# A change to a kernel

A Trainium2 kernel in raw Bass. Each change is traced through the code before it is run; then its result is given, and at the end why.

## The inputs

From the reference program:

~~~python
D_MODEL = 1024
BATCH = 1
SEQ = 256
DEPTH = 2
GRID_W = 64
CTX_LEN = 256
EPS = 1e-6
N_Q_HEADS = 8
N_KV_HEADS = 2
HEAD_DIM = 64
Q_PER_KV = N_Q_HEADS // N_KV_HEADS
ATTN_WIDTH = N_Q_HEADS * HEAD_DIM
KV_WIDTH = N_KV_HEADS * HEAD_DIM
Q_BLOCK = 128
ROPE_THETA = 10000.0
POOL_WINDOWS = (2, 4, 8, 16)
POOL_GROUP = 128
POOL_WIDTH = POOL_GROUP * len(POOL_WINDOWS)
SG_GROUPS = 4
SG_GROUP_WIDTH = 128
SG_CHUNK = 128
SG_WIDTH = SG_GROUPS * SG_GROUP_WIDTH
CONV_WIDTH = 512
CONV_K = 3
EVEN_IN = ATTN_WIDTH + 2 * KV_WIDTH + POOL_WIDTH
ODD_IN = 2 * SG_WIDTH + 3 * CONV_WIDTH
MIX_WIDTH = ATTN_WIDTH + POOL_WIDTH
N_GROUPS = 4
EXPERTS_PER_GROUP = 4
N_EXPERTS = N_GROUPS * EXPERTS_PER_GROUP
TOP_K = 2
D_EXPERT = 256
ROPE_THETA_2 = 500000.0
NEG_INF = -1e30
NORM_EPS = 1e-6
POS_OFFSET_MAX = 512
PARTIAL_ROT = HEAD_DIM // 4
N_BRANCH = 4
BRANCH_W = 4 * HEAD_DIM
D_FF = 4 * D_MODEL
MLA_HEADS = 4
MLA_NOPE = 64
MLA_ROPE = 32
MLA_V = 64
MLA_Q_LORA = 256
MLA_KV_LORA = 128
def setup_inputs(seed=0):
    out = dict(first_inputs(seed))
    for name, value in second_inputs(seed + 1).items():
        if name != "x":
            out[name + "_2"] = value
    return out
def setup_inputs(seed=0):
    import zlib
    import numpy as np
    out = dict(_drawn_inputs(seed))
    spreads = {}
    factors = {'q_gain': 6.211,
     'k_gain': 5.76,
     'sg_gain': 2.795,
     'router_g_b': 8.0,
     'router_e_b': 8.0,
     'norm1_g_2': 2.725,
     'mla_q_norm_g_2': 8.0,
     'mla_kv_norm_g_2': 8.0,
     'fox_f_bias_2': 3.177,
     'final_g_2': 2.725}
    for name, (base, spread) in spreads.items():
        noise = np.random.default_rng([zlib.crc32(name.encode()), seed]).standard_normal(out[name].shape)
        drawn = base * np.exp(spread * noise) if base else spread * noise
        out[name] = __import__('jax').numpy.asarray(drawn.astype(out[name].dtype))
    for name, factor in factors.items():
        out[name] = (out[name] * factor).astype(out[name].dtype)
    return out
~~~

## The kernel

This version passes the check below. Parts that the changes do not touch are left out, as marked.

~~~python
from contextlib import ExitStack
from itertools import chain
from concourse import mybir
from concourse.alu_op_type import AluOpType as ALU
F32 = mybir.dt.float32
I32 = mybir.dt.int32
ACT = mybir.ActivationFunctionType
AX = mybir.AxisListType.X
P = 128
EPS = 1e-6
NEG = -1e30
TWO_PI = 6.283185307179586
PIECE = 2048
NRAW = 4
NHL = 3
FIRST = 2
PE_PIECES = (4, 5, 6, 7)
VE_PIECES = (8, 9)
LATE = (10, 11)
F32R = mybir.dt.float32r
ZW = (312, 512, 512, 416, 512, 256)
CST = dict(ident=(0, 128), ones=(128, 128), tri=(256, 128), mask=(384, 256), cadd=(640, 30),
           cmul=(670, 30), ropc=(700, 128), rops=(828, 128), inv=(956, 28))
NCST = 984
COL = dict(n1a=(0, 16), n2a=(16, 16), n1b=(32, 16), n2b=(48, 16), modb=(64, 96), c=(160, 8),
           cc=(168, 8), ps=(176, 4), cw=(180, 12), sgw=(192, 512), plw=(704, 512),
           rw=(1216, 320), gq=(1536, 4), gkv=(1540, 2), pe=(1542, 128))
NCOL = 1670
ROW = dict(qkg=(0, 640), sgg=(640, 512), sgb=(1152, 512), rb=(1664, 40), fb=(1704, 8),
           fg=(1712, 1024), gb=(2736, 4096))
NROW = 6832
RKEEP = 1712
class Engine:
    def __init__(self, key, chained):
        self.key, self.chained, self.n, self.queue = key, chained, 0, []
    def do(self, fns, *after):
        fns = fns if isinstance(fns, list) else [fns]
        if self.chained and self.n:
            after = (*after, (self.key, self.n))
        self.n += 1
        self.queue.append((after, fns, self.key, 1))
        return (self.key, self.n)
    def dma(self, fn, key, count, *after):
        self.queue.append((after, [fn], key, 16))
        return (key, count)
def tokens(after):
    for t in after:
        if t is None:
            continue
        if callable(t):
            yield from tokens([t()])
        elif isinstance(t, (list, dict)):
            yield from tokens(list(t.values()) if isinstance(t, dict) else t)
        else:
            yield t
def replay(engine, unit, sems):
    seen = {}
    for after, fns, key, inc in engine.queue:
        need = {}
        for k, v in tokens(after):
            need[k] = max(need.get(k, 0), v)
        for k, v in need.items():
            if seen.get(k, 0) < v:
                unit.wait_ge(sems[k], v)
                seen[k] = v
# ... lines 66 to 70 left out
def build(nc, t_in, out, dbg=None):
    with ExitStack() as ctx:
        base = nc.sbuf_base + (-nc.sbuf_base) % 64
        arena = ctx.enter_context(nc.sbuf_tensor("arena", [P, 52500], F32))
        del arena
        where = [base]
        def at(name, off, *shape, dt=F32, parts=P):
            return nc.alloc_sbuf_tensor_at(name, [parts, *shape], dt, offset=off)
        def sb(name, *shape, dt=F32, parts=P):
            n = 1
            for d in shape:
                n *= d
            off = where[0]
            where[0] += 4 * n + (-4 * n) % 32
            return at(name, off, *shape, dt=dt, parts=parts)
        S = {}
# ... lines 87 to 97 left out
        S["x"] = sb("x", 2, 1024)
        S["xn"] = sb("xn", 2, 1024)
        S["s1"] = sb("s1", 1024)
        S["s2"] = sb("s2", 1024)
        S["grow"] = sb("grow", 2, 1024)
        S["acc"] = sb("acc", 2, 512)
        S["hT"] = sb("hT", 8, 256)
        S["raw"] = [sb(f"raw{i}", PIECE) for i in range(NRAW)]
# ... lines 106 to 128 left out
        S["ps"] = ctx.enter_context(nc.psum_tensor("ps", [P, 8, 512], F32))
        plan = emit(S, t_in, out, None, None)[0]
        _, engines, ndma = emit(S, t_in, out, plan, dbg)
        sems = {k: ctx.enter_context(nc.semaphore(f"s_{k}")) for k in
                ["pe", "ac", "ve", "po", "out", *[f"w{i}" for i in range(NRAW)],
                 *[f"d{i + 1}" for i in range(ndma)], *(["dbg"] if dbg else [])]}
        block = ctx.enter_context(nc.Block())
        @block.sync
        def _(e):
            replay(engines["sp"], e, sems)
            e.wait_ge(sems["out"], 32)
            if dbg:
                e.wait_ge(sems["dbg"], 16 * dbg.n)
        @block.tensor
        def _(e):
            replay(engines["pe"], e, sems)
        @block.scalar
        def _(e):
            replay(engines["ac"], e, sems)
        @block.vector
        def _(e):
            replay(engines["ve"], e, sems)
        @block.gpsimd
        def _(e):
            replay(engines["po"], e, sems)
def emit(S, t_in, out, plan, dbg):
    pe, ac, ve, po, sp = (Engine("pe", False), Engine("ac", True), Engine("ve", True),
                          Engine("po", True), Engine("sp", False))
    cst, col, row, mcol, sil, st, cadj, rt, lf, posi, tab16, x, xn, s1, s2, grow, acc, hT, z, big, ar, ps = (
        S[k] for k in ("cst", "col", "row", "mcol", "sil", "st", "cadj", "rt", "lf", "posi", "tab16", "x", "xn",
                       "s1", "s2", "grow", "acc", "hT", "z", "big", "ar", "ps"))
    H3, Y3 = (S["hTh"], S["hTl"]), (S["yTh"], S["yTl"])
    def C(name):
        a, n = CST[name]
        return cst[:, a:a + n]
    def K(name, a=0, n=None):
        b, m = COL[name]
        return col[:, b + a:b + (m if n is None else a + n)]
    def R(name, a=0, n=None):
        b, m = ROW[name]
        return row[:, b + a:b + (m if n is None else a + n)]
    bank_free = [[] for _ in range(8)]
    turn = dict(A=0, B=0)
    def take(pool):
        b = (0 if pool == "A" else 4) + turn[pool]
        turn[pool] = (turn[pool] + 1) % 4
        return b
    def take2():
        b = 0 if turn["A"] in (0, 3) else 2
        turn["A"] = (b + 2) % 4
        return b
    def mm(o, l, r, first, last):
        return lambda e: e.matmul(o, l, r, start=first, stop=last)
    def mm3(o, l, r, first, last):
        return [mm(o, l[0], r[0], first, False), mm(o, l[0], r[1], False, False), mm(o, l[1], r[0], False, last)]
    def tr(o, i, n=P):
        return lambda e: e.transpose(o, i, C("ident")[0:n, 0:n])
    def bc(ap, n, at=1):
        a = ap.unsqueeze(at)
        return a.broadcast_to([*a.shape[:at], n, *a.shape[at + 1:]])
    def TT(o, a, b, op):
        return lambda e: e.tensor_tensor(o, a, b, op)
    def TS(o, a, x1, x2, op0, op1=None):
        if op1 is None:
            return lambda e: e.tensor_scalar(o, a, x1, None, op0)
        return lambda e: e.tensor_scalar(o, a, x1, x2, op0, op1)
    def STT(o, a, s, b, op0, op1):
        return lambda e: e.scalar_tensor_tensor(out=o, in0=a, scalar=s, in1=b, op0=op0, op1=op1)
    def CP(o, a):
        return lambda e: e.tensor_copy(o, a)
    def AC(o, a, f=ACT.Copy, **kw):
        return lambda e: e.activation(o, a, f, **kw)
    def RED(o, i, op):
        return lambda e: e.tensor_reduce(o, i, AX, op)
    def ADDMAX(o, a, b, m):
        return lambda e: e.tensor_tensor_reduce(o, a, b, 1.0, -3e38, ALU.add, ALU.max, m)
    def RCP(o):
        return lambda e: e.reciprocal(o, o)
    def dump(name, ap, tok):
        if dbg is not None:
            dbg(name, ap, tok, sp)
    two = lambda a: a.rearrange("p (g n) -> p g n", g=2)
# ... lines 211 to 219 left out
    def chunk(n):
        if n not in chunks:
            c = chunks[n] = Chunk()
            c.free = c.pe = None
            c.ready = None
        return chunks[n]
    raw_no = {}
    def send_loads(upto):
        while state["dma"] < min(upto, len(noted) if plan is None else len(plan)):
# ... lines 229 to 241 left out
            c.landed = (f"w{r % NRAW}", 16 * (r // NRAW + 1))
            before = chunk(order[r - NRAW]) if r >= NRAW else None
            sp.dma(lambda e, c=c, src=src: e.dma_start(c.raw, src), *c.landed,
                   (lambda before=before: before.free) if before is not None else None)
    order = []
    def send_splits(n, most=NHL):
# ... lines 248 to 250 left out
        while state["split"] < len(items):
# ... lines 252 to 260 left out
            if m > n and r >= NRAW and chunk(order[r - NRAW]).free is None:
                break
            if not split and how is not None:
                if how[2] == 0 and acc_user(how[1] % 2) is None or accs == acc_limit[0] and m > n:
                    assert m > n
# ... lines 266 to 268 left out
            c = chunk(m)
            if not split:
                if how is not None:
                    c.free = [adaln_acc(c, *how)]
                continue
# ... lines 274 to 277 left out
            c.hi, c.lo = S["hi"][k][:, 0:w], S["lo"][k][:, 0:w]
            before = slot_user.get(k)
            slot_user[k] = c
            wait = (lambda before=before: before.pe) if before is not None else None
            th = ac.do(AC(c.hi, c.raw), c.landed, wait, hl_free[k])
            eng = po if how == "po" else ve
            tl = eng.do(TT(c.lo, c.raw, c.hi.bitcast(F32), ALU.subtract), th)
            c.ready = [th, tl]
            c.free = [th, tl]
    def load(src, parts=P, split=True, lo="ve"):
        noted.append((src, parts, split, lo if split else None))
        return loaded(split)
    def load_acc(src, how):
        noted.append((src, P, False, how))
        return loaded(False)
    def loaded(split):
        n = at_chunk[0]
        at_chunk[0] += 1
        send_loads(n + 1)
        send_splits(n)
        send_loads(n + 1 + NRAW)
        c = chunk(n)
        if not split:
            c.ready = [c.landed]
        return c
    def barrier():
        noted.append(None)
        assert state["split"] == at_chunk[0]
        at_chunk[0] += 1
        state["split"] = at_chunk[0]
        next_slot[0] = NHL - 1
        send_loads(at_chunk[0])
    def ahead(most):
        send_loads(at_chunk[0] + NRAW)
        send_splits(at_chunk[0], most)
    def used(c, t):
        c.pe = t
        if c.free is None or c.free_is_pe:
            c.free, c.free_is_pe = [t], True
    Chunk.free_is_pe = False
    ndma = 0
    def small(dst, src, *after):
        nonlocal ndma
        ndma += 1
        return sp.dma(lambda e: e.dma_start(dst, src), f"d{ndma}", 16, *after)
    zf = z[:, :, :].rearrange("p t n -> p (t n)")
    cx = zf[:, 0:2048].rearrange("p (t n) -> p t n", t=2)
    t_c = small(sil[:, :], t_in["colp"][:, 160:176])
    send_loads(2)
    t_cst = small(cst[:, :], t_in["cst"])
    send_loads(4)
    t_col = small(col[:, :], t_in["colp"])
    t_x = small(x[:, :, :], t_in["x"])
    t_cx = small(cx, t_in["ctx"])
    t = ac.do(AC(st[:, 0:16], sil[:, :], ACT.Exp, scale=-1.0), t_c)
    ve.do(TS(st[:, 0:16], st[:, 0:16], 1.0, None, ALU.add), t)
    ve.do(RCP(st[:, 0:16]))
    t_sil = ve.do(TT(sil[:, :], sil[:, :], st[:, 0:16], ALU.mult))
    acc_free = [None, None]
    acc_used, acc_last, acc_limit = {}, [None, None], [1]
    t_mcol, t_grow, t_gb = {}, {}, {}
    def acc_user(a):
        return acc_free[a] if acc_last[a] is None else acc_used.get(acc_last[a])
    def adaln_acc(c, l, piece, i, eng):
        a = piece % 2
        wv = kn(c.raw, 4)
        if i == 0:
            before, acc_last[a] = acc_user(a), (l, piece)
        if eng == "po":
            s = sil[:, 4 * i:4 * i + 4].unsqueeze(2).broadcast_to([P, 4, 512])
            po.do(TT(wv, wv, s, ALU.mult), c.landed, t_sil)
            po.do(TT(c.raw[:, 0:1024], c.raw[:, 0:1024], c.raw[:, 1024:2048], ALU.add))
            if i == 0:
                return po.do(TT(acc[:, a, :], wv[:, 0, :], wv[:, 1, :], ALU.add), before)
            po.do(TT(wv[:, 0, :], wv[:, 0, :], wv[:, 1, :], ALU.add))
            return po.do(TT(acc[:, a, :], acc[:, a, :], wv[:, 0, :], ALU.add))
        for k in range(4):
            s = sil[:, 4 * i + k:4 * i + k + 1]
            if i == k == 0:
                t = ve.do(TS(acc[:, a, :], wv[:, k, :], s, None, ALU.mult), c.landed, t_sil, before)
            else:
                t = ve.do(STT(acc[:, a, :], wv[:, k, :], s, acc[:, a, :], ALU.mult, ALU.add), c.landed)
        return t
    def part_of(piece):
        part, half = piece // 2, piece % 2
        return part, half, {0: 0, 1: 1, 3: 2, 4: 3}.get(part)
    def adaln_gate(l, piece, b, tp):
        part, half, _ = part_of(piece)
        g = 0 if part == 2 else 1
        dst = grow[:, g, 512 * half:512 * half + 512]
        tv = ve.do(TT(dst, dst, ps[:, b, :], ALU.add), tp, t_gb[(l, g)])
        bank_free[b] = [tv]
        t_grow[(l, g, half)] = tv
    def adaln_sum(l, piece, eng="ve"):
        part, half, j = part_of(piece)
        for i in range(2):
            c = load_acc(t_in["wmod"][l, piece, :, 2048 * i:2048 * i + 2048], (l, piece, i, eng))
        a, t = piece % 2, c.free
        def rest():
            b = take("B")
            if j is None:
                tp = pe.do([mm(ps[:, b, :], C("ones"), acc[:, a, :], True, True)], t, t_cst, bank_free[b])
                acc_used[(l, piece)] = tp
                adaln_gate(l, piece, b, tp)
            else:
                tp = pe.do([mm(ps[:, b, q:q + 1], acc[:, a, 128 * q:128 * q + 128], C("ones")[:, 0:1], True, True)
                            for q in range(4)], t, t_cst, bank_free[b])
                acc_used[(l, piece)] = tp
                m0 = 32 * l + 8 * j + 4 * half
                tv = ve.do(TT(mcol[:, m0:m0 + 4], ps[:, b, 0:4], K("modb", 48 * l + 8 * part + 4 * half, 4), ALU.add),
                           tp, t_col)
                bank_free[b] = [tv]
                t_mcol[(l, j)] = tv
        return rest
    def adaln_pe(l, piece, cdst=None):
        part, half, j = part_of(piece)
        sv = sil[:, :].rearrange("p (w k) -> p w k", w=2)
        b = take("B")
        for i in range(2):
            w = load(t_in["wmod"][l, piece, :, 2048 * i:2048 * i + 2048], split=False)
            wv = kn(w.raw, 4)
            fns = []
            for k in range(4):
                o = 4 * i + k
                if j is None:
                    fns.append(mm(ps[:, b, :], sil[:, o:o + 1].broadcast_to([P, P]), wv[:, k, :], o == 0, o == 7))
                else:
                    fns.append(mm(ps[0:2, b, :], sv[:, :, o], wv[:, k, :], o == 0, o == 7))
            tp = pe.do(fns, w.landed, t_sil, bank_free[b] if i == 0 else None)
            used(w, tp)
        a = piece % 2
        if j is not None:
            r2 = acc[0:2, a, :]
            ta = ac.do(AC(r2, ps[0:2, b, :]), tp, acc_free[a])
            bank_free[b] = [ta]
        def rest():
            if j is None:
                adaln_gate(l, piece, b, tp)
                return None
            b2 = take("B")
            acc_free[a] = pe.do([tr(ps[:, b2, 2 * q:2 * q + 2], r2[:, 128 * q:128 * q + 128], 2) for q in range(4)], ta,
                                t_cst, bank_free[b2])
            m0 = 32 * l + 8 * j + 4 * half
            bias = K("modb", 48 * l + 8 * part + 4 * half, 4)
            pv2 = ps[:, b2, 0:8].rearrange("p (q w) -> p q w", w=2)
            fns = [TT(mcol[:, m0:m0 + 4], pv2[:, :, 0], bias, ALU.add)]
            if cdst is not None:
                fns.append(TT(cdst, pv2[:, :, 1], bias, ALU.add))
            t_mcol[(l, j)] = t = ve.do(fns, acc_free[a], t_col)
            bank_free[b2] = [t]
            return t
        return rest
    def gate_bias(l, g, *free):
        n0 = 2736 + (2 * l + g) * 1024
        t_gb[(l, g)] = small(grow[:, g, :], t_in["rowp"][0:1, n0:n0 + 1024].broadcast_to([P, 1024]), *free)
    def rstd(dst, ss, inv_n, tmp, *after):
        ve.do(TS(ss, ss, inv_n, EPS, ALU.mult, ALU.add), *after)
        ve.do(TS(tmp.bitcast(I32), ss.bitcast(I32), 1, None, ALU.arith_shift_right))
        ve.do(TS(dst.bitcast(I32), tmp.bitcast(I32), -1.0, 1597463007.0, ALU.mult, ALU.add))
        for _ in range(3):
            ve.do(STT(tmp, dst, -0.5, dst, ALU.mult, ALU.mult))
            ve.do(TT(tmp, tmp, ss, ALU.mult))
            t = ve.do(STT(dst, tmp, 1.5, dst, ALU.add, ALU.mult))
        return t
    hT_free, xn_free, s1_free, s2_free = [], [], [], []
    def norm_stats(src, after, buf=s1, c0=0, *free):
        q = buf[:, 0:512]
        for h in range(2):
            for t in range(2):
                ta = ac.do(AC(q, src[:, t, 512 * h:512 * h + 512], ACT.Square,
                              accum_out=st[:, c0 + 2 * h + t:c0 + 2 * h + t + 1]),
                           after[2 * h + t] if isinstance(after, list) else after, *free)
        ss = st[:, c0:c0 + 2]
        ve.do(TT(ss, ss, st[:, c0 + 2:c0 + 4], ALU.add), ta)
        return st[:, c0 + 4:c0 + 6], rstd(st[:, c0 + 4:c0 + 6], ss, 1.0 / 1024, st[:, c0 + 6:c0 + 8])
    def norm_diag(src, after, buf=s1, c0=0, *free):
        r, t_r = norm_stats(src, after, buf, c0, *free)
        dg = buf[:, 512:768].rearrange("p (t n) -> p t n", t=2)
        return dg, ve.do([TS(dg[:, t, :], C("ident"), r[:, t:t + 1], None, ALU.mult) for t in range(2)], t_r, t_cst,
                         *free)
    def norm_T(src, diag, scale, shift, t_sc, f32, parts, *free):
        dg, t_d = diag
        res = {}
        for k in range(0, 8, 2):
            b = take("B")
# ... lines 463 to 477 left out
            ta = ac.do(AC(hi, f), tv, *free)
            tl = (po if k % 4 else ve).do(TT(lo, f, hi.bitcast(F32), ALU.subtract), ta, *free)
            res[k // 2] = [ta, tv, tl]
        s1_free[:] = [tp]
        return res
    def split_cols(f, parts, *after):
        th = ac.do(AC(parts[0], f), *after)
        tl = ve.do(TT(parts[1], f, parts[0].bitcast(F32), ALU.subtract), th, *after)
        return [th, tl]
    def pair(t, k):
        return t[k // 2] if isinstance(t, dict) else t
    def cond_scale(l, which, norm, dst):
        sc = mcol[:, 32 * l + 16 * which + 8:32 * l + 16 * which + 16]
        return ve.do(STT(dst, sc, 1.0, norm, ALU.add, ALU.mult), t_mcol[(l, 2 * which + 1)], t_col)
    def rows_of(src, wd, jobs, lo="ve", pool="B"):
        banks = [take(pool) for _ in jobs]
        for i in range(2):
# ... lines 495 to 503 left out
            used(w, toks[-1])
        return list(zip(banks, toks))
    def cols_of(src, hs, t_h, lo="ve"):
        w = load(src, lo=lo)
        wh, wl = kn(w.hi, 8), kn(w.lo, 8)
        b = take("B")
        for i in range(2):
            for k in range(8):
                tp = pe.do(mm3(ps[:, b, 256 * i:256 * i + 256], [q[:, k, 128 * i:128 * i + 128] for q in (wh, wl)],
                               [q[:, k, :] for q in hs], k == 0, k == 7), w.ready, pair(t_h, k), bank_free[b])
        used(w, tp)
        return b, tp
# ... lines 516 to 530 left out
    def weave(tasks, width, filler):
        live, tasks = [], list(tasks)
        while live or tasks:
            while tasks and len(live) < width:
                live.append(tasks.pop(0))
            for g in list(live):
                if next(g, "end") == "end":
                    live.remove(g)
                else:
                    filler()
    dgx = norm_diag(x, t_x, s1, 0, t_sil)
    dgc = norm_diag(cx, t_cx, s2, 32)
    ctx_pieces, before = [], None
    for piece in range(4):
        part, half = piece // 2, piece % 2
        rest = adaln_pe(0, piece, cadj[:, part, 4 * half:4 * half + 4])
        if before is not None:
            ctx_pieces.append(before())
        before = rest
    ctx_pieces.append(before())
    t_row = small(row[:, :], t_in["rowp"][0:1, 0:RKEEP].broadcast_to([P, RKEEP]))
    t_pos = small(posi[:, :], t_in["pos"])
    gate_bias(0, 0)
# ... lines 554 to 558 left out
                 zf[:, 2048:4096].rearrange("p (k n) -> p k n", k=8), Y3)
    tz = []
    r = rows_of(t_in["we_kv"], 256, [(H3, th, 0), (H3, th, 1), (Y3, thc, 0), (Y3, thc, 1)])
    for i, (b, tp) in enumerate(r):
        c0 = 512 if i < 2 else 1280
        tt = ve.do(CP(z[:, i % 2, c0:c0 + 256], ps[:, b, 0:256]), tp, thc, ("pe", pe.n))
        bank_free[b] = [tt]
    for t, (b, tp) in enumerate(rows_of(t_in["we_q"], 512, [(H3, th, 0), (H3, th, 1)])):
        tt = ve.do(CP(z[:, t, 0:512], ps[:, b, :]), tp)
        bank_free[b] = [tt]
    t_qk = tt
    for t, (b, tp) in enumerate(rows_of(t_in["we_p"], 512, [(H3, th, 0), (H3, th, 1)])):
        tt = ac.do(AC(z[:, t, 768:1280], ps[:, b, :]), tp)
        bank_free[b] = [tt]
        tz.append(tt)
    hT_free[:] = [tp]
    yT_free = [tp]
    barrier()
    t_hl = tp
    first = [adaln_pe(0, piece) for piece in PE_PIECES[:FIRST]]
    s1_free[:] = []
    for t in range(2):
        ve.do(TT(s1[:, 0:640], z[:, t, 0:640], z[:, t, 0:640], ALU.mult), s1_free[:], t_qk)
        ve.do(RED(st[:, 8 + 12 * t:18 + 12 * t], s1[:, 0:640].rearrange("p (h d) -> p h d", d=64), ALU.add))
        ve.do(TT(s1[:, 640:768], z[:, t, 1280:1408], z[:, t, 1280:1408], ALU.mult))
        t_r = ve.do(RED(st[:, 18 + 12 * t:20 + 12 * t], s1[:, 640:768].rearrange("p (h d) -> p h d", d=64), ALU.add))
    t_r = rstd(st[:, 32:56], st[:, 8:32], 1.0 / 64, st[:, 56:80], t_r)
    qT = big[:, 0:1024].rearrange("p (i n) -> p i n", i=4)
    kT = big[:, 1024:1536]
    for t in range(2):
        zq = z[:, t, 0:640].rearrange("p (h d) -> p h d", d=64)
        zc = z[:, t, 1280:1408].rearrange("p (h d) -> p h d", d=64)
        r = st[:, 32 + 12 * t:42 + 12 * t].unsqueeze(2).broadcast_to([P, 10, 64])
        rc = st[:, 42 + 12 * t:44 + 12 * t].unsqueeze(2).broadcast_to([P, 2, 64])
        ve.do(TT(zq, zq, r, ALU.mult), t_row)
        ve.do(TT(z[:, t, 0:640], z[:, t, 0:640], R("qkg"), ALU.mult))
        po.do(TT(zc, zc, rc, ALU.mult), t_r, t_row)
        t_kc = po.do(TT(z[:, t, 1280:1408], z[:, t, 1280:1408], R("qkg", 512, 128), ALU.mult))
        cosv, sinv = C("ropc")[:, 64 * t:64 * t + 64], C("rops")[:, 64 * t:64 * t + 64]
        z5 = z[:, t, 0:640].rearrange("p (h a b j) -> p h a b j", a=2, b=2, j=16)
        s5 = s2[:, 0:640].rearrange("p (h a b j) -> p h a b j", a=2, b=2, j=16)
        v4 = sinv.rearrange("p (a b j) -> p a b j", a=2, b=2)
        ve.do([TT(s1[:, 0:640].rearrange("p (h d) -> p h d", d=64), zq, bc(cosv, 10), ALU.mult)]
              + [TT(s5[:, :, a, q, :], z5[:, :, a, 1 - q, :], bc(v4[:, a, q, :], 10), ALU.mult)
                 for a in range(2) for q in range(2)])
        t_q = ve.do(TT(z[:, t, 0:640], s1[:, 0:640], s2[:, 0:640], ALU.add))
    s1_free[:], s2_free[:] = [], []
    for rest in first:
        rest()
    tq = []
    for i in (5, 4, 0, 1, 2, 3):
        b = take("B")
        c0 = 128 * i if i < 5 else 1280
        tp = pe.do([tr(ps[:, b, 128 * t:128 * t + 128], z[:, t, c0:c0 + 128]) for t in range(2)],
                   t_kc if i == 5 else t_q, bank_free[b])
        dst = qT[:, i, :] if i < 4 else (kT[:, 256:512] if i == 4 else kT[:, 0:256])
        t_ = ac.do(AC(dst, ps[:, b, 0:256]), tp, t_hl)
        bank_free[b] = [t_]
        tq.append(t_)
    pT = big[:, 1536:5632].rearrange("p (u k n) -> p u k n", u=4, k=4)
    pbuf = big[:, 5632:7680].rearrange("p (u n) -> p u n", u=4)
    pT_free, pb_free = [None] * 4, [None] * 4
    o_bank = {}
    yf = ar[:, 4096:6144].rearrange("p (k n) -> p k n", k=8)
    ty = {}
    def y_parts(k, t):
        ty[k // 2] = split_cols(yf[:, k:k + 2, :], [q[:, k:k + 2, :] for q in Y3], t, t_hl)
    vno = [0]
    def head(i, s):
        lo = 64 * s
        u = (2 * i + s) % 4
        for t in range(2):
            v = vno[0] % 4
            vno[0] += 1
            b = take("A")
            tp = pe.do([mm(ps[:, b, :], qT[lo:lo + 64, i, 128 * t:128 * t + 128], kT[lo:lo + 64, :], True, True)],
                       tq, bank_free[b])
            m, sm = st[:, 80 + v:81 + v], st[:, 84 + v:85 + v]
            ve.do(RED(m, ps[:, b, :], ALU.max), tp, pb_free[v])
            tv = ve.do(TS(m, m, -0.125, None, ALU.mult))
            ta = ac.do(AC(pbuf[:, v, :], ps[:, b, :], ACT.Exp, bias=m, scale=0.125, accum_out=sm), tv, pb_free[v])
            bank_free[b] = [ta]
            yield
            ve.do(RCP(sm), ta)
            tv = ve.do(TS(pbuf[:, v, :], pbuf[:, v, :], sm, None, ALU.mult))
            b = take("B")
            tp = pe.do([tr(ps[:, b, 128 * k:128 * k + 128], pbuf[:, v, 128 * k:128 * k + 128]) for k in range(4)],
                       tv, bank_free[b])
            pb_free[v] = tp
            t_p = ac.do(AC(pT[:, u, :, 128 * t:128 * t + 128], ps[:, b, :].rearrange("p (k n) -> p k n", k=4)), tp,
                        pT_free[u])
            bank_free[b] = [t_p]
            yield
        b = take("B")
        fns = []
        for k in range(4):
            vv = z[:, k % 2, 1408 + lo:1472 + lo] if k < 2 else z[:, k % 2, 640 + lo:704 + lo]
            fns.append(mm(ps[lo:lo + 64, b, 0:256], vv, pT[:, u, k, :], k == 0, k == 3))
        tp = pe.do(fns, t_p, bank_free[b])
        pT_free[u] = tp
        t_ = ve.do(CP(yf[lo:lo + 64, i, :], ps[lo:lo + 64, b, 0:256]), tp, t_hl)
        bank_free[b] = [t_]
        if i % 2 and s:
            y_parts(i - 1, t_)
    def pooling():
        w = load(t_in["pm"], split=False)
        pm = w.raw.rearrange("p (k g n) -> p k g n", k=2, g=4)
        ta = []
        for g in range(0, 4, 2):
            b = take("B")
            tp = pe.do([mm(ps[:, b, 256 * i:256 * i + 256], z[:, k, 768 + 128 * (g + i):896 + 128 * (g + i)],
                           pm[:, k, g + i, :], k == 0, k == 1) for i in range(2) for k in range(2)],
                       w.landed, tz, bank_free[b])
            used(w, tp)
            ta.append(ac.do(AC(s1[:, 256 * g:256 * g + 512], ps[:, b, :]), tp, t_q))
            bank_free[b] = [ta[-1]]
        yield
        for g in range(4):
            b = take("B")
            tp = pe.do([mm(ps[:, b, 0:256], K("plw", 128 * g, 128), s1[:, 256 * g:256 * g + 256], True, True)],
                       ta[g // 2], t_col, bank_free[b])
            tv = ve.do(TS(yf[:, 4 + g, :], ps[:, b, 0:256], K("ps", g, 1), None, ALU.mult), tp, t_hl)
            bank_free[b] = [tv]
            if g % 2:
                y_parts(3 + g, tv)
            yield
        s1_free[:] = [tp]
    def conditions():
        before = None
        for piece in VE_PIECES:
            rest = adaln_sum(0, piece, "po")
            for _ in range(5):
                yield
            if before is not None:
                before()
            before = rest
        yield
        before()
    for piece in PE_PIECES[FIRST:]:
        adaln_pe(0, piece)()
    def later():
        if next(cond, "end") == "end" and not ended:
            ended.append(1)
            barrier()
            ahead(1)
    cond, ended = conditions(), []
    weave([pooling(), *[head(i, s) for i in range(4) for s in range(2)]], 4, later)
    assert ended
    hl_free[0] = hl_free[1] = [("pe", pe.n)]
    hl_free[2] = [t_hl]
    tx, tp = out_proj(t_in["we_out"], Y3, ty, (0, 0))
    dump("x0", x, tx)
    gfree = tx[-1:]
    cT_free = []
    def router(l, t_h):
        L = rt[:, 0:40].rearrange("p (t n) -> p t n", t=2)
        b = take("B")
        rw = K("rw", 160 * l, 160).rearrange("p (k n) -> p k n", k=8)
        fns = []
        for t in range(2):
            fns += [mm(ps[:, b, 20 * t:20 * t + 20], hT[:, k, 128 * t:128 * t + 128], rw[:, k, :],
                       k == 0, k == 7) for k in range(8)]
        tp = pe.do(fns, t_h, t_col, bank_free[b])
        tv = ve.do(TT(L, ps[:, b, 0:40].rearrange("p (t n) -> p t n", t=2), bc(R("rb", 20 * l, 20), 2),
                      ALU.add), tp, t_row)
        bank_free[b] = [tv]
        G, E_ = L[:, :, 0:4], L[:, :, 4:20]
        gm, gs = rt[:, 40:42], rt[:, 42:44]
        m1, m2, d = rt[:, 44:46], rt[:, 46:48], rt[:, 48:50]
        w1, w2 = rt[:, 50:52], rt[:, 52:54]
        v3 = lambda a, n: rt[:, a:a + n].rearrange("p (t n) -> p t n", t=2)
        ge, gk, gc, em, k1, k2, cu, comb, pen = (v3(56, 8), v3(64, 8), v3(72, 8), v3(80, 32), v3(112, 32),
                                                 v3(144, 32), v3(176, 32), v3(208, 32), v3(240, 8))
        b3 = lambda a, n: a.unsqueeze(2).broadcast_to([P, 2, n])
        def first_only(k, c):
            ve.do([lambda e, t=t: e.tensor_tensor_scan(c[:, t, :], k[:, t, :], k[:, t, :], 0.0,
                                                       ALU.add, ALU.bypass) for t in range(2)])
            ve.do(STT(k, c, 1.0, k, ALU.is_equal, ALU.mult))
# ... lines 737 to 752 left out
        ta = ac.do(AC(d, d, ACT.Exp), tv)
# ... lines 754 to 759 left out
        def to_rows():
            b = take("B")
            tp = pe.do([tr(ps[0:16, b, 128 * t:128 * t + 128], comb[:, t, :]) for t in range(2)], tv, bank_free[b])
            t_ = ve.do(CP(tab16[:, :], ps[0:16, b, 0:256]), tp, cT_free[:])
            bank_free[b] = [t_]
            return t_
        return to_rows
    hidh, hidl, ex = S["hidh"], S["hidl"], S["ex"][:, :].rearrange("p (u n) -> p u n", u=4)
    def experts(l, t_h, extra):
        ex_free, hid_free, tps = [None, None], [None, None], [None, None]
        done = {}
        rests = []
        for e_ in range(18):
            if e_ < 16:
# ... lines 774 to 809 left out
            if e_ >= 2:
                q = e_ - 2
                w = load(t_in["wdn"][l, q // 2, :, 2048 * (q % 2):2048 * (q % 2) + 2048], lo="po")
                wh, wl = kn(w.hi, 2), kn(w.lo, 2)
                fns = []
# ... lines 815 to 826 left out
            if e_ in extra:
                if rests:
                    rests.pop(0)()
                rest = extra[e_]()
                if rest is not None:
                    rests.append(rest)
        for rest in rests:
            rest()
        hT_free[:] = [tp]
        cT_free[:] = [tp]
# ... lines 837 to 851 left out
    acc_limit[0] = 4
    extra = {e_: (lambda e_=e_: adaln_sum(1, e_ - 2)) for e_ in range(2, 12)}
    for piece in LATE:
        extra[piece + 2] = lambda piece=piece: adaln_sum(0, piece)
    kept = []
    for piece in (10, 11):
        extra[piece + 4] = lambda piece=piece: kept.append(adaln_sum(1, piece))
    tx = experts(0, th, extra)
    gate_bias(1, 1, tx[-1:])
    dump("x1", x, tx)
    t_sc = cond_scale(1, 0, K("n1a", 8, 8), cadj[:, 3, :])
    th = norm_T(x, norm_diag(x, tx, s1, 0, s1_free[:]), cadj[:, 3, :], mcol[:, 32:40], t_sc, hT, H3, hT_free[:])
    v_ = xn[:, :, :].rearrange("p t n -> p (t n)")[:, 0:1024].rearrange("p (t n) -> p t n", t=2)
    for t, (b, tp) in enumerate(rows_of(t_in["wo_v"], 512, [(H3, th, 0), (H3, th, 1)])):
        tv = ve.do(CP(v_[:, t, :], ps[:, b, :]), tp, xn_free[:])
        bank_free[b] = [tv]
        ve.do(TT(s1[:, 512 * t:512 * t + 512], v_[:, t, :], v_[:, t, :], ALU.mult), s1_free[:])
# ... lines 869 to 871 left out
    for t in range(2):
        zg = v_[:, t, :].rearrange("p (g c) -> p g c", g=4)
        ve.do(TT(zg, zg, st[:, 16 + 4 * t:20 + 4 * t].unsqueeze(2).broadcast_to([P, 4, 128]), ALU.mult))
        t_v = ve.do(TT(v_[:, t, :], v_[:, t, :], R("sgg"), ALU.mult), t_row)
    uT = zf[:, 0:1024].rearrange("p (g n) -> p g n", g=4)
    hxT = zf[:, 1024:2048].rearrange("p (g n) -> p g n", g=4)
# ... lines 878 to 882 left out
    for name, dst in (("wo_u", uT), ("wo_hx", hxT), ("wo_bg", bgT)):
# ... lines 884 to 887 left out
        if name == "wo_u":
            for rest in kept:
                rest()
            t_u = ta
        if name == "wo_hx":
            for g in range(4):
                b = take("B")
                tp = pe.do([mm(ps[:, b, 128 * t:128 * t + 128], v_[:, t, 128 * g:128 * g + 128],
                               K("sgw", 128 * g, 128), True, True) for t in range(2)], t_v, t_col, bank_free[b])
                s_ = s2[:, 256 * g:256 * g + 256]
                tv = ve.do(TT(s_.rearrange("p (t n) -> p t n", t=2), ps[:, b, 0:256].rearrange("p (t n) -> p t n", t=2),
# ... lines 899 to 901 left out
                if g % 2:
                    yt[g // 2] = split_cols(uT[:, g - 1:g + 1, :], [q[:, g - 1:g + 1, :] for q in Y3], tv)
            xn_free[:] = [tp]
    for j in range(2):
        b, tp = cols_of(t_in["wo_cg"][j], H3, th)
        tv = ve.do(TT(zT[:, 2 * j:2 * j + 2, 1:257], two(ps[:, b, :]), hxT[:, 2 * j:2 * j + 2, :], ALU.mult), tp, ta)
        bank_free[b] = [tv]
# ... lines 909 to 917 left out
    tx, tp = out_proj(t_in["wo_out"], Y3, yt, (1, 0))
# ... lines 919 to 921 left out
    T = [K("plw", 56 * i, 56) for i in range(6)]
# ... lines 923 to 931 left out
    PI = 3.1415925
# ... lines 933 to 944 left out
    def area(n):
        a = off[0]
        off[0] += n
        return ar[:, a:a + n]
# ... lines 949 to 959 left out
    cmpb = area(400)
    cmb = acc[:, :, :].rearrange("p a n -> p (a n)")
    oTs = S["oTs"][:, :].rearrange("p (n i m) -> p n i m", n=4, i=2)
    mzb = xn[:, :, :].rearrange("p t n -> p (t n)")
    mixf = mzb.rearrange("p (k n) -> p k n", k=8)
    dmask = K("sgw").rearrange("p (t n) -> p t n", t=2)
# ... lines 966 to 981 left out
    def layer2(l, tx):
        th = norm_T(x, norm_diag(x, tx, s1, 0, s1_free[:]), K("n1b", 8 * l, 8), None, t_col, hT, H3, hT_free[:])
        zo = [0]
        for wd in ZW:
            zo.append(zo[-1] + wd)
        tz = []
        for i, wd in enumerate(ZW):
            r = rows_of(t_in["wz"][l, :, 8 * zo[i]:8 * zo[i] + 8 * wd], wd, [(H3, th, 0), (H3, th, 1)],
                        lo="po" if i % 2 else "ve")
            for t, (b, tp) in enumerate(r):
                o, i_ = z[:, t, zo[i]:zo[i] + wd], ps[:, b, 0:wd]
# ... lines 993 to 1015 left out
        def lift():
            for i in range(4):
                while not lifts:
                    yield
                n = lifts.pop(0)
                w = load(t_in["wbr"][l, n], split=False)
                wv = w.raw.rearrange("p (k d) -> p k d", k=2)
                if i == 3:
                    assert n in (2, 3) and len(to) == 4
                    hl_free[2] = [("pe", pe.n)]
                    hl_free[0] = [("po", po.n), ("ve", ve.n)]
                    barrier()
                    ahead(2)
                for d in range(0, 8, 2):
# ... lines 1030 to 1039 left out
                    elif i < 3:
                        tsum[d] = (g2, po.do(TT(g2, g2, tsum[d][0], ALU.add), t, tsum[d][1]))
                    else:
                        mx = mixf[:, d:d + 2, :]
                        t = ve.do(TT(mx, g2, tsum[d][0], ALU.add), tsum[d][1], to[0], xn_free[:])
                        ts[d // 2] = split_cols(mx, [q[:, d:d + 2, :] for q in H3], t, ("pe", pe.n))
                    yield
        ts = {}
        def fillers():
            yield from gate_tiles()
            yield from lift()
        gen = fillers()
        def fill():
            next(gen, None)
        Z = lambda t, a, n: z[:, t, a:a + n]
        zr = z[:, :, 312:1080].rearrange("p t (h d) -> p t h d", d=64)
        zi = z[:, :, 0:288].rearrange("p t (h d) -> p t h d", d=32)
        SM = 288
        RQ, VV, ML, FQ, FV = 312, 1080, 1336, 1752, 2264
        tok = {}
        HB = lambda ap, h: ap[64 * (h % 2):64 * (h % 2) + 64]
        causal = lambda t, n: C("mask")[:, 256 - n:256]
        to = {}
        def indexer():
            t_i = rope(zi[:, :, :, 0:8], 4, 24, tz[0])
            b = take("B")
            tp = pe.do([tr(ps[:, b, 256 * i + 128 * t:256 * i + 128 * t + 128], Z(t, 128 * i, 128))
                        for i in range(2) for t in range(2)], t_i, bank_free[b])
            ta1 = ac.do(AC(mq[:, 0:2, :], ps[:, b, :].rearrange("p (i n) -> p i n", i=2)), tp, t_hl)
# ... lines 1069 to 1071 left out
            td = ve.do([CP(kd[:, t, :].rearrange("p (r d) -> p r d", r=4), bc(Z(t, 256, 32), 4)) for t in range(2)],
                       s2_free[:])
            tp = pe.do([tr(ps[:, b, 128 * t:128 * t + 128], kd[:, t, :]) for t in range(2)], td, bank_free[b])
            kiT = mq[:, 2, :]
            ta2 = ac.do(AC(kiT, ps[:, b, 0:256]), tp)
# ... lines 1077 to 1081 left out
            for t in (1, 0):
# ... lines 1083 to 1117 left out
                ve.do(TS(wk, wk, -2e38, NEG, ALU.is_gt, ALU.mult))
                tok["sel"] = ve.do(TT(dmask[:, t, 0:nk], wk, mk_, ALU.min), tok.get("dmfree"))
                yield
            s1_free[:] = []
            s2_free[:] = [tok["sel"]]
        def heads():
            tok["r"] = t_h = rope(zr[:, :, :, 0:16], 8, 16, tz[1], tz[2])
            for dst, c0 in ((nq[:, 0], 0), (nq[:, 1], 128), (dq[:, 0], 448), (dq[:, 1], 576)):
                b = take("B")
                tp = pe.do([tr(ps[:, b, 128 * t:128 * t + 128], Z(t, RQ + c0, 128)) for t in range(2)], t_h,
                           bank_free[b])
                ta = ac.do(AC(dst, ps[:, b, 0:256]), tp, t_hl)
                bank_free[b] = [ta]
            for i, c0 in enumerate((320, 384, 704)):
                b = take("B")
                k2 = mzb[:, 256 * i:256 * i + 256].rearrange("p (t n) -> p t n", t=2)
                td = po.do([CP(k2[:, t, :].rearrange("p (r d) -> p r d", r=2), bc(Z(t, RQ + c0, 64), 2))
                            for t in range(2)], t_h, xn_free[:])
                tp = pe.do([tr(ps[:, b, 128 * t:128 * t + 128], k2[:, t, :]) for t in range(2)], td, bank_free[b])
                tok["kk"] = ac.do(AC(kk[:, i], ps[:, b, 0:256]), tp, t_hl)
                bank_free[b] = [tok["kk"]]
            xn_free[:] = [tp]
            yield
        def compress():
            t_h = tok["r"]
            w2 = [load(t_in["wcmp"][l, :, 2048 * s:2048 * s + 2048], parts=64, split=False) for s in range(2)]
            b = take("B")
            tp = pe.do([tr(ps[0:64, b, 256 * s + 128 * t:256 * s + 128 * t + 128], Z(t, c0, 64))
                        for s, c0 in ((0, RQ + 256), (1, VV)) for t in range(2)], t_h, tz[2], bank_free[b])
            kcT = mzb[0:64, 1024:1536]
            t_ = ac.do(AC(kcT, ps[0:64, b, :]), tp, xn_free[:])
            bank_free[b] = [t_]
            G = pbs[1][0:64, 0:1024].rearrange("p (s m c) -> p s m c", s=2, m=32)
            fns = []
            for s in range(2):
                src = kcT[:, 256 * s:256 * s + 256]
                fns.append(CP(G[:, s, :, 15], K("pe", 64 * l + 32 * s, 32)[0:64, :]))
                for hh in range(2):
                    fns.append(CP(G[:, s, 16 * hh:16 * hh + 16, 0:15],
                                  src[:, 16 * hh:16 * hh + 240].rearrange("p (w m) -> p m w", m=16)))
            tv = po.do(fns, t_, pb_user[1], t_hl, t_col)
            yield
            kvc = cmpb[0:64, 0:32].rearrange("p (s c) -> p s c", s=2)
# ... lines 1161 to 1174 left out
            b = take("B")
            tp = pe.do([tr(ps[0:15, b, 0:64], kvc[:, 0, 0:15], 64), tr(ps[0:15, b, 64:128], kvc[:, 1, 0:15], 64)],
                       tv, bank_free[b])
            t_vc = ve.do([CP(kr[:, 0:64], ps[0:15, b, 0:64]), CP(kr[:, 64:128], ps[0:15, b, 0:64]),
# ... lines 1179 to 1185 left out
            b = take("B")
            tp = pe.do([tr(ps[:, b, 0:15], kr, 15)], t_vc, bank_free[b])
            t_kc = ve.do(CP(kct[:, 0:15], ps[:, b, 0:15]), tp)
            bank_free[b] = [t_kc]
            yield
            b = take2()
            pcp = cmpb[:, 256:376].rearrange("p (t h c) -> p t h c", t=2, h=4)
            tp = pe.do([mm(ps[:, b + h % 2, 32 * t + 16 * (h // 2):32 * t + 16 * (h // 2) + 15],
                           HB(nq, h)[:, h // 2, 128 * t:128 * t + 128], HB(kct, h)[:, 0:15], True, True)
                        for t in range(2) for h in range(4)], t_kc, tok["kk"], bank_free[b], bank_free[b + 1])
            ca, cm = C("cadd"), C("cmul")
            fns = []
# ... lines 1198 to 1219 left out
            for t in range(2):
                bb = take("B")
                tp = pe.do([tr(ps[0:15, bb, 128 * h:128 * h + 128], pcp[:, t, h, :]) for h in range(4)], tv,
                           bank_free[bb])
                tok["cmp"] = ac.do(AC(pcT[:, :, 128 * t:128 * t + 128],
# ... lines 1225 to 1227 left out
        def attend(name, q, k, scale, mask, gate, toks, slot, then=None):
            pT = pTs[slot]
            for t in range(2):
# ... lines 1231 to 1244 left out
                tv = ve.do(RCP(sm), ta)
                if gate is not None:
                    tv = ve.do(TT(sm, sm, gate[:, t, :], ALU.mult), tok["sg"])
                pap = pb[:, 0:4 * n].rearrange("p (h n) -> p h n", h=4)
                tv = po.do(TT(pap, pap, sm.unsqueeze(2).broadcast_to([P, 4, n]), ALU.mult), tv)
                yield
                for kt in range(t + 1):
                    bb = take("B")
                    tp = pe.do([tr(ps[:, bb, 128 * h:128 * h + 128], pap[:, h, 128 * kt:128 * kt + 128])
                                for h in range(4)], tv, bank_free[bb])
                    dst = pT[0][:, :, 128 * t:128 * t + 128] if kt == 0 else pT[1]
# ... lines 1256 to 1259 left out
            tok[name] = ta
            if then is not None:
                then()
        def values(n, paths, toks, slots):
# ... lines 1264 to 1279 left out
        def pv(a, h, slot):
            return [(Z(0, a(h), 64), pTs[slot][0][:, h, :], 0), (Z(1, a(h), 64), pTs[slot][1][:, h, :], 128)]
# ... lines 1282 to 1334 left out
        def mla():
            mz = mzb.rearrange("p (t n) -> p t n", t=2)
            done = lambda: values(0, lambda h: [(mz[:, 0, 768 + 64 * h:832 + 64 * h], pTs[0][0][:, h, :], 0),
                                                (mz[:, 1, 768 + 64 * h:832 + 64 * h], pTs[0][1][:, h, :], 128)],
                                  tok["mla"], [0])
            yield from attend("mla", lambda h, t: mq[0:96, h, 128 * t:128 * t + 128], lambda h, n: mk[0:96, h, 0:n],
                              96 ** -0.5, causal, None, lambda: tok["mk"], 0, done)
# ... lines 1342 to 1388 left out
        def dsa():
            done = lambda: values(3, lambda h: pv(lambda h: VV + 192, h, 0), tok["dsa"], [0])
            yield from attend("dsa", dsa_q, kkh(2), 0.125, lambda t, n: dmask[:, t, 0:n], None,
                              lambda: [tok["kk"], tok["sel"]], 0, done)
        def nsa_sel():
            yield from attend("nsel", nsa_q, kkh(0), 0.125, causal, sgl[:, :, 4:8], lambda: tok["kk"], 0)
        def nsa_win():
            done = lambda: values(1, lambda h: [(tok["vct"], tok["pcT"][:, h, :], 0)]
                                  + pv(lambda h: VV + 64, h, 0) + pv(lambda h: VV + 128, h, 1),
                                  [tok["cmp"], tok["nsel"], tok["nwin"]], [0, 1])
            yield from attend("nwin", nsa_q, kkh(1), 0.125, causal, sgl[:, :, 8:12], lambda: tok["kk"], 1, done)
        pb_user, pT_user = [None, None], [None, None]
        for _ in heads():
# ... lines 1402 to 1405 left out
        for _ in gen:
# ... lines 1407 to 1412 left out
        tx, tp = out_proj(t_in["wout"][l], H3, ts, None, lo="po")
# ... lines 1414 to 1464 left out
    tx, _ = layer2(0, tx)
    tx, pt = layer2(1, tx)
    t_fg = small(grow[:, 0, :], t_in["rowp"][0:1, 1712:2736].broadcast_to([P, 1024]), *pt)
    r, t_r = norm_stats(x, tx, s1, 0, s1_free[:])
# ... lines 1469 to 1475 left out
    def put(name, v):
        a, n = CST[name]
        c[:, a:a + n] = v
# ... lines 1479 to 1501 left out
def layout(np, i):
    def rows(w, n):
        k, m = w.shape[-2] // P, w.shape[-1] // n
        lead = w.shape[:-2]
        w = w.reshape(*lead, k, P, m, n)
        r = len(lead)
        return np.ascontiguousarray(np.transpose(w, (*range(r), r + 2, r + 1, r, r + 3)).reshape(*lead, m, P, k * n))
    def cols(v):
        return v.reshape(-1, P).T
# ... lines 1511 to 1515 left out
    def put(name, v):
        b, n = COL[name]
        colp[:v.shape[0], b:b + n] = v
# ... lines 1519 to 1539 left out
    d["rowp"] = np.concatenate([np.tile(qg, 8), np.tile(kg, 2), a["sg_gain"].reshape(-1), a["sg_b"].reshape(-1),
# ... lines 1541 to 1587 left out
def kernel(**inputs):
# ... lines 1589 to 1593 left out
    t_in = {k: nc.dram_tensor(f"in_{k}", v.shape, mybir.dt.from_np(v.dtype), kind="ExternalInput").ap()
            for k, v in arrays.items()}
    out = nc.dram_tensor("out_x", (P, 2, 1024), F32, kind="ExternalOutput").ap()
# ... lines 1597 to 1601 left out
~~~

## The check

Each version is built for the chip and then run in the instruction-level simulator with its race detector on. The run must end, and the outputs must be finite and agree with the reference within bounds. A version can fail by a data race, a semaphore race, a deadlock, NaN or inf, wrong values, a read of memory that it has not written, or a refusal by the build. The simulator fills memory that was never written with NaN and refuses most reads of bytes that still belong to an earlier tile.

## Change 1, to the kernel above

~~~diff
--- before.py
+++ after.py
@@ -14,6 +14,7 @@
 NRAW = 4
 NHL = 3
 FIRST = 2
+WAIT = 26
 PE_PIECES = (4, 5, 6, 7)
 VE_PIECES = (8, 9)
 LATE = (10, 11)
@@ -684,18 +685,15 @@
             yield
         s1_free[:] = [tp]
     def conditions():
-        before = None
+        rests = []
         for piece in VE_PIECES:
-            rest = adaln_sum(0, piece, "po")
-            for _ in range(5):
-                yield
-            if before is not None:
-                before()
-            before = rest
-        yield
-        before()
-    for piece in PE_PIECES[FIRST:]:
-        adaln_pe(0, piece)()
+            rests.append(adaln_sum(0, piece, "po"))
+            yield
+        for _ in range(WAIT):
+            yield
+        for rest in rests:
+            rest()
+            yield
     def later():
         if next(cond, "end") == "end" and not ended:
             ended.append(1)
~~~

### Trace

1. Hunks in order.
 - Hunk 1 adds the constant `WAIT = 26`. `FIRST = 2` stays as a context line.
 - Hunk 2a rewrites `conditions()`. Both `adaln_sum(0, piece, "po")` calls for pieces 8 and 9 now come one yield apart, then 26 yields follow, then the two `rest()` calls. It touches `acc[:, 0:2]`, the raw slots, one B bank per `rest()`, and `mcol` 24:32.
 - Hunk 2b deletes `for piece in PE_PIECES[FIRST:]: adaln_pe(0, piece)()`. It touches `acc[0:2]`, two B banks per piece, four raw loads, `acc_free` and some `mcol` columns.

2. Yield count in hunk 2a. Does `cond` still end before `assert ended`? The new generator yields 2 + 26 + 2 = 30 times, so the 31st `next` returns "end". `weave` calls the filler once per non-final step. `pooling` yields 1 + 4 = 5 times. Each `head` yields 2 per `t`, so 4, and eight heads give 32. That makes 37 filler calls. The 31st runs `barrier()` and `ahead(1)`, so the assertion holds. The old count was 11 yields, with the end at call 12.

3. Chunk bookkeeping at `barrier()`. The loads inside the weave are the `pm` load of the first `pooling` step, then `load_acc` for piece 8 (two chunks) and piece 9 (two chunks). All five are requested by filler call 2. The `barrier` asserts `state["split"] == at_chunk[0]`. Each `load` calls `send_splits(n)`, and the lookahead has to stop at the `None` that `barrier` noted. The bodies of `send_splits` and `send_loads` are partly left out, but the plan is re-made by the first `emit`, so removing four chunks keeps the two passes consistent.

4. Accumulators held together. Piece 8 has `a = 0` and piece 9 has `a = 1`, so holding both until the end does not overlap bytes. At i == 0, `acc_user(a)` reads `acc_free[a]` because `acc_last[a]` is None. Is that still set without pieces 6 and 7? Context pieces 0 to 3 run `adaln_pe` with `j` of 0 or 1, and each assigns `acc_free[a] = pe.do(...)`. Piece 2 leaves the token for `a = 0` and piece 3 for `a = 1`. Nothing between them and piece 8 writes `acc`, because pieces 4 and 5 have `j is None` and skip that branch. The Pool write therefore waits on the last PE reader.

5. The late `rest()`. It takes a B bank, and the PE waits on `t = c.free` (the final Pool token), `t_cst` and `bank_free[b]`. The captured `a, t` are locals of each `adaln_sum` call, so two pending closures do not share them. The Pool instructions wait on DMA landings, `t_sil` and `before`. The slot of the fourth chunk after `pm` depends on PE matmuls queued earlier. No cycle appears on the printed lines. The DVE add into `mcol` waits on `tp` and `t_col`, and `bank_free[b] = [tv]` guards the bank.

6. Lookahead for pieces 10 and 11 after the barrier. By then `acc_used[(0, 8)]` and `acc_used[(0, 9)]` exist, since both `rest()` calls precede the generator's end. Step 4's bookkeeping carries on normally.

7. The deleted loop. `PE_PIECES = (4, 5, 6, 7)` and `FIRST = 2`, so `PE_PIECES[FIRST:]` is (6, 7). The other user is `first = [adaln_pe(0, piece) for piece in PE_PIECES[:FIRST]]`, which covers 4 and 5 only. What did 6 and 7 produce? `part_of(6)` gives part 3, half 0, j = 2, and `part_of(7)` gives part 3, half 1, j = 2. With l = 0, `m0 = 32 * l + 8 * j + 4 * half` is 16 and 20. So the two calls wrote `mcol[:, 16:20]` and `mcol[:, 20:24]`.

8. Is there another writer of `mcol[:, 16:24]`? The printed layer 0 calls are:
 - pieces 0 to 3, giving j = 0 and 1, columns 0:16;
 - pieces 4 and 5, gate, `grow`;
 - pieces 8 and 9, part 4, j = 3, columns 24:32;
 - pieces 10 and 11 in `LATE`, part 5, gate.
 The layer 1 calls start at column 32: `adaln_sum(1, e_ - 2)` for e_ 2 to 11, plus pieces 10 and 11. None reaches 16:24. Lines 106 to 128 and 554 to 558 are left out, so an initial fill of `mcol` cannot be read there. A fill would give missing shifts rather than NaN.

9. Who reads those columns? `cond_scale` forms the scale from `mcol[:, 32 * l + 16 * which + 8 : ... + 16]`. For l = 0, which = 1 that is 24:32, and it waits on `t_mcol[(0, 3)]`, which pieces 8 and 9 still set. The shift is the preceding eight columns. The printed layer 1 call shows the convention: `norm_T(x, ..., cadj[:, 3, :], mcol[:, 32:40], t_sc, ...)`, with 32:40 paired to the scale in 40:48. The matching call before `experts(0, th, extra)` lies in left-out lines 837 to 851. A pre-expert norm with `which = 1` needs the shift 16:24, and the passing code spent four loads of weights to compute it.

10. Does the build stop on a missing token? `t_mcol[(0, 2)]` is no longer a key, and a lookup would raise `KeyError`. The printed layer 1 call passes only `t_sc`, and `cond_scale` looks up only the odd j. By that pattern the build gets through, though the left-out lines leave this possible.

11. Effect at run time. `mcol` columns 16:24 are SBUF bytes without a writer, so the simulator holds NaN there. The shift is added inside `norm_T`, so `hT` and its split parts `H3` become NaN. The `router` matmuls and every expert matmul follow, then `x` and the output. If the bytes held finite leftovers instead, the values would be wrong.

12. Forecast. The reworked waiting in `conditions` closes: 31 of 37 filler calls, separate accumulators, and tokens intact. The deleted loop does not: the second-norm shift of layer 0 loses its only visible producer on every schedule. The expected first symptom is NaN from the unwritten shift. An explicit refusal of the unwritten read, a build-time `KeyError`, or finite wrong values are less likely forms of the same fault.

Verdict before the run: it produces NaN or inf (chance of passing: 4 in 100).

### Result

The version read memory that it had not written, or went out of bounds.

~~~text
RuntimeError: Attempt to read data for sbuf tensor mcol_52 (id: 10) accessed memory that's uninitialized
~~~

## Trying a fix

Steps 7, 8 and 11 found it: the message's uninitialized tensor `mcol_52` is `mcol`, whose columns 16:24 lost their writers, pieces 6 and 7, with the deleted loop. Restoring that loop at its old place supplies them and keeps the new `conditions()`.

~~~diff
--- before.py
+++ after.py
@@ -695,4 +695,6 @@
             rest()
             yield
+    for piece in PE_PIECES[FIRST:]:
+        adaln_pe(0, piece)()
     def later():
         if next(cond, "end") == "end" and not ended:
~~~

Both halves of the layer 0 shift are written again before the weave, and the chunk order is that of the passing kernel. Piece 8 then waits on the transpose of piece 6 and piece 9 on that of piece 7, so `acc` stays guarded. The 30 yields still end within 37 filler calls. The remaining risk is the later barrier and both sums in flight, in split and load lookahead lines that are left out; it looks small. Chance of passing: 91 in 100.

The patched version passed the check.

The pass confirms that restoring the two calls for pieces 6 and 7 cures the fault and that the reworked `conditions()` runs beside them; the patched version was not run on a chip. No order is added beyond what those calls had before. The patch gives up one part of the change, the deletion of the loop, and keeps the rest. The lookahead risk named in the forecast, in left-out lines, did not show in this run.

## Why change 1 failed

The deciding rule is that, for most reads, every byte needs a writer before its first read. It comes from the check. Before the change the deleted calls stood ahead of the weave and wrote these columns.

The message names neither the columns nor the reading instruction; the columns follow from the printed calls and from the patch, which restores only their writers. The reader is likely the layer 0 norm before `experts(0, th, extra)`, in left-out lines. A chip would likely be harmed too: that norm would add whatever SBUF holds (inferred, not run).

The trace in hindsight. The cause was right, but the way of failing was forecast wrongly. Steps 7 and 8 decided it.

False: step 11, "`hT` and its split parts `H3` become NaN", and step 12, "The expected first symptom is NaN from the unwritten shift"; the simulator refused the read of `mcol` itself. Step 12 listed that refusal as less likely.

Recounted and sound: 30 yields against 37 filler calls, and `m0` of 16 and 20. The patched version passed with the new `conditions()` in place, which agrees with steps 2, 3, 5 and 6. It does not test the guard that step 4 reads from pieces 2 and 3, because with the loop restored pieces 8 and 9 wait on pieces 6 and 7.

The first result settles the doubt of step 8 (no initial fill of the bytes read) and that of step 10 (no `KeyError`; the build went through). Step 9 inferred the reader from the layer 1 call, because the layer 0 call is left out.

To carry over. When a change rewrites one generator and also drops a neighbouring loop, list the columns which that loop wrote and look for another writer of each. If a column that is still read has none and the check refuses most reads of unwritten memory, expect in most cases the refusal at the first read, before any NaN can spread.
